# Two-layer modulated network: gated linear recurrence, global and window attention, feed-forward

A Trainium2 kernel in Tile, and a series of changes to it. Each change is traced through the code, then its result is given.

Each of two layers normalises the residual, projects it, runs a bidirectional gated linear recurrence, global attention and window attention, then an output projection and a gated feed-forward block. TensorE multiplies operands split into `hi` and `lo` parts, with ScalarE, VectorE and GpSimd doing the splits, evacuations and elementwise work. SBUF tiles are placed at fixed byte offsets, so many names share bytes: weights pass through a six-slot ring (`wslot`) behind a two-slot raw ring, and the recurrence, the queries and the keys reuse regions based at `X0`, `H0` and `A0`. PSUM is eight one-bank tiles handed out in rings by `bank`. Tracked accesses in code order set the semaphores, while a generator, `prep_all`, interleaves the preparation of later attention units with the main loop of the current one.

## The inputs

The reference program's inputs, by name, type and shape:

~~~text
x: float32 [1, 1024, 1024]
c: float32 [1, 1024]
ctx: float32 [1, 256, 1024]
c_ctx: float32 [1024]
w_mod: float32 [2, 1024, 6144]
b_mod: float32 [2, 6144]
norm1_g: float32 [2, 1024]
w_in: float32 [2, 1024, 2048]
lru_conv_w: float32 [2, 4, 512]
lru_conv_b: float32 [2, 512]
lru_w_a: float32 [2, 2, 8, 64, 64]
lru_b_a: float32 [2, 2, 512]
lru_w_x: float32 [2, 2, 8, 64, 64]
lru_b_x: float32 [2, 2, 512]
lru_lam: float32 [2, 2, 512]
ga_q_norm_g: float32 [2, 64]
ga_k_norm_g: float32 [2, 64]
wa_sink: float32 [2, 4]
w_out: float32 [2, 1024, 1024]
norm2_g: float32 [2, 1024]
w_up: float32 [2, 1024, 5632]
ffn_conv_w: float32 [2, 3, 5632]
ffn_conv_b: float32 [2, 5632]
w_down: float32 [2, 2816, 1024]
final_norm_g: float32 [1024]
~~~

## The kernel

This version passes the check below. Parts that the changes do not touch are left out, as marked.

~~~python
import math
from contextlib import ExitStack
from itertools import chain
import numpy as np
import concourse.bass as bass
import concourse.tile as tile
from concourse import mybir
F32 = mybir.dt.float32
F32R = mybir.dt.float32r
BF16 = mybir.dt.bfloat16
AF = mybir.ActivationFunctionType
OP = mybir.AluOpType
AX = mybir.AxisListType
P = 128
D = 1024
KT = D // P
SEQ = 1024
CTX = 256
TOK = SEQ + CTX
DEPTH = 2
HD = 64
DFF = 2816
NH = DFF // P
EPS = 1e-6
CHUNKS = {"c": (0, CTX), "A": (CTX, 512), "B": (CTX + 512, 512), "B0": (CTX + 512, 256), "B1": (CTX + 768, 256)}
PAD = 1288
PC, PL = 2, 260
NROW = 116
O_N1, O_N2, O_CW, O_CB, O_BA, O_BX, O_LAM, O_BM, O_FG = 0, 8, 16, 32, 36, 44, 52, 60, 108
SB0 = 16640
SB_END = 229368
HI_M, HI_V, LO_M, LO_V = 1, (), 4, (0,)
POOL_STAT = (3,)
class Region:
    def __init__(self, b, base, size):
        self.b, self.base, self.size, self.at = b, base, size, 0
    def take(self, name, shape, dtype=F32):
        t = self.b.sb(name, shape, dtype, self.base + self.at)
        n = int(np.prod(shape[1:])) * (2 if dtype == BF16 else 4)
        self.at += (n + 31) // 32 * 32
        assert self.at <= self.size, (name, self.at, self.size)
        return t
class Builder:
    def __init__(self, tc, io):
        self.tc, self.nc, self.io = tc, tc.nc, io
        self.n = 0
        self.ps_i = {}
    def sb(self, name, shape, dtype, off):
        self.n += 1
        return self.nc.alloc_sbuf_tensor_at(f"{name}_{self.n}", list(shape), dtype, offset=off).ap()
    def bank(self, ring):
        i = self.ps_i.get(ring, 0)
        self.ps_i[ring] = i + 1
        return self.banks[ring[i % len(ring)]]
    def act(self, out, in_, func=AF.Copy, **kw):
        return self.nc.scalar.activation(out, in_, func, **kw)
    def mm(self, out, lhsT, rhs, start, stop):
        return self.nc.tensor.matmul(out, lhsT, rhs, start=start, stop=stop)
    def tr(self, out, in_, n=P):
        return self.nc.tensor.transpose(out, in_, self.ident[:n, :n])
    def stt(self, out, in0, scalar, in1, op0, op1, eng=None):
        return (eng or self.nc.vector).scalar_tensor_tensor(out, in0, scalar, in1, op0=op0, op1=op1)
    def split(self, hi, lo, src, pool_lo=False):
        self.act(hi, src)
        if pool_lo:
            self.nc.gpsimd.tensor_tensor(lo, src, hi.bitcast(F32), op=OP.subtract)
        else:
            self.nc.vector.tensor_sub(lo, src, hi.bitcast(F32))
    def gemm(self, out, terms):
        n = len(terms) * 3
        i = 0
        for (wh, wl), (xh, xl) in terms:
            for a, b in ((wh, xh), (wh, xl), (wl, xh)):
                self.mm(out, a, b, i == 0, i == n - 1)
                i += 1
    def layout(self):
        at = SB0
        def reg(size):
            nonlocal at
            r = Region(self, at, size)
            at += size
            return r
# ... lines 83 to 92 left out
    def wslot(self, off=None):
        if off is None:
            off = self.W0 + (self.w_i % 6) * 4096
            self.w_i += 1
        return self.sb("w", [P, 1024], F32R, off)
    def rawslot(self):
        t = self.sb("raw", [P, 1024], F32, self.R0 + (self.r_i % 2) * 4096)
        self.r_i += 1
        return t
    def weight(self, src, kk, n, offs=(None, None), pool_lo=True):
        raw = self.rawslot()
        self.nc.sync.dma_start(raw.rearrange("p (k n) -> p k n", k=kk), src)
        hi, lo = self.wslot(offs[0]), self.wslot(offs[1])
        self.split(hi, lo, raw, pool_lo=pool_lo)
        return hi.rearrange("p (k n) -> p k n", k=kk), lo.rearrange("p (k n) -> p k n", k=kk)
    def xtile(self, k, ch):
        if ch == "c":
            t = self.sb("ac", [P, 2, CTX], F32R, self.A0 + (32 + k) * 2048)
            return t[:, 0], t[:, 1]
        i = (0 if ch == "A" else 16) + 2 * k
        return tuple(self.sb("a", [P, 512], F32R, self.A0 + (i + j) * 2048) for j in range(2))
    def xlo(self, k, ch):
        if ch == "c":
            return self.A0 + (32 + k) * 2048 + 1024
        return self.A0 + ((0 if ch == "A" else 16) + 2 * k + 1) * 2048
    def new_x(self, chunks):
        return {ch: [self.xtile(k, ch) for k in range(KT)] for ch in chunks}
# ... lines 120 to 165 left out
    def htiles(self):
        return [self.sb("h", [P, TOK], F32, self.H0 + k * 5120) for k in range(KT)]
    def params_early(self):
        nc, io = self.nc, self.io
        craw = self.sb("craw", [16, P], F32, self.X0 + 4096)
        nc.sync.dma_start(craw[0:8], io["c"][0].rearrange("(k p) -> k p", p=P))
        nc.sync.dma_start(craw[8:16], io["c_ctx"].rearrange("(k p) -> k p", p=P))
        ps = self.bank((6,))
        self.tr(ps[:, :16], craw, 16)
        nc.vector.memset(self.cond, 0.0)
        self.act(self.cond[:, :, 0:2], ps[:, :16].rearrange("p (c k) -> p k c", c=2), AF.Silu)
# ... lines 177 to 232 left out
    def mod_step(self, l, step, raw=None):
# ... lines 234 to 247 left out
        nc.vector.tensor_copy(s, self.mod_ps[:, :256])
        ps = self.bank((6,))
        for f in range(2):
            self.tr(ps[:, f * P:(f + 1) * P], s[:, f * P:(f + 1) * P])
        v = ps[:, :256].rearrange("p (f g c) -> p c g f", f=2, g=4)
        bm = self.pcol[l][:, O_BM + 8 * j:O_BM + 8 * j + 8].rearrange("p (g f) -> p g f", f=2)
        for c in range(2):
            nc.vector.tensor_tensor(self.mod[l][:, j, c].rearrange("p (g f) -> p g f", f=2), v[:, c], bm,
                                    op=OP.add)
        if j in (1, 4):
            w = 0 if j == 1 else 1
            g = self.pcol[l][:, (O_N1, O_N2)[w]:(O_N1, O_N2)[w] + 8]
            for c in range(2):
                self.stt(self.gs[l][:, w, c], self.mod[l][:, j, c], 1.0, g, OP.add, OP.mult)
    def rstd_from(self, out, v, t):
        nc = self.nc
        self.act(out, v, AF.Sqrt)
        nc.vector.reciprocal(out, out)
        nc.vector.tensor_tensor(t, out, out, op=OP.mult)
        nc.vector.tensor_tensor(t, t, v, op=OP.mult)
        nc.vector.tensor_scalar(t, t, -0.5, 1.5, op0=OP.mult, op1=OP.add)
        nc.vector.tensor_tensor(out, out, t, op=OP.mult)
    def stats_add(self, ch, k):
        nc = self.nc
        c0, n = CHUNKS[ch]
        src = self.h[k][:, c0:c0 + n]
        if k < 2:
            acc = self.sb("acc", [P, n], F32, self.T0 + 2048 * k)
            self.act(acc, src, AF.Square)
            self.acc = [acc] if k == 0 else self.acc + [acc]
        else:
            z = k in POOL_STAT
            sq = self.sb("sq", [P, n], F32, self.T0 + 2048 * (2 + k % 3))
            self.act(sq, src, AF.Square)
            (nc.gpsimd if z else nc.vector).tensor_tensor(self.acc[z], self.acc[z], sq, op=OP.add)
    def stats_fin(self, ch):
        nc = self.nc
        n = CHUNKS[ch][1]
        nb = n // P
        ps = self.bank((6,))
        for b in range(nb):
            for z in range(2):
                self.mm(ps[:, b:b + 1], self.acc[z][:, b * P:(b + 1) * P], self.ones, z == 0, z == 1)
        s = self.small[{"A": 0, "B": 1, "c": 2, "B0": 1, "B1": 2}[ch]]
        v, y, t = s[:, 0:nb], s[:, 8:8 + nb], s[:, 16:16 + nb]
        nc.vector.tensor_scalar(v, ps[:, :nb], 1.0 / D, EPS, op0=OP.mult, op1=OP.add)
        self.rstd_from(y, v, t)
        return y
    def norm_apply(self, l, w, ch, x, y):
        nc = self.nc
        c0, n = CHUNKS[ch]
        c = 1 if ch == "c" else 0
        bc = self.bank((4, 5))
        for b in range(n // P):
            self.tr(bc[:, b * P:(b + 1) * P], y[:, b:b + 1].to_broadcast([P, P]))
        for k in range(KT):
# ... lines 304 to 307 left out
            if k in (2, 5):
                self.act(t, t, AF.Identity, bias=sh)
                self.act(hi, t)
                nc.gpsimd.tensor_tensor(lo, t, hi.bitcast(F32), op=OP.subtract)
                continue
            self.act(hi, t, AF.Identity, bias=sh)
            self.stt(lo, t, sh, hi.bitcast(F32), OP.add, OP.subtract)
    def stats(self, ch):
        for k in range(KT):
            self.stats_add(ch, k)
        return self.stats_fin(ch)
    def norm(self, l, w, ch, x):
        self.norm_apply(l, w, ch, x, self.stats(ch))
    def load_bd(self, l):
        nc = self.nc
        bd = self.sb("bd", [P, 2, 2, 4, P], F32, self.H0 + 6 * 5120)
        nc.gpsimd.memset(bd, 0.0)
        for a, name in ((0, "lru_w_a"), (1, "lru_w_x")):
            for o in range(2):
                for d in range(2):
                    src = self.io[name][l, d].rearrange("(t o) c e -> o c t e", o=2)[o]
                    nc.sync.dma_start(bd[64 * o:64 * o + 64, a, d, :, 64 * o:64 * o + 64], src)
        self.bd = bd
    def proj(self, l, i, ch, x, w, ring):
        n = CHUNKS[ch][1]
        ps = self.bank(ring)
        self.gemm(ps[:, :n], [((w[0][:, k], w[1][:, k]), x[ch][k]) for k in range(KT)])
        return i, ch, ps[:, :n]
    def lru_evac(self, l, i, ch, ps):
        ct, gate = divmod(i, 2)
        c0, n = CHUNKS[ch]
        if not gate:
            r = self.lru_raw(ct)
            p0 = PC if ch == "c" else PL + c0 - CTX
            self.act(r[:, p0:p0 + n], ps)
        else:
            self.act(self.lru_gate(ct)[:, c0:c0 + n], ps, AF.Gelu_apprx_tanh)
    def lslot(self, i, w=TOK):
        return self.sb("lru", [P, w], F32, self.X0 + i * 5120 + (32 if i else 0))
    def lru_raw(self, ct):
        if ct not in self.raws:
            r = self.raws[ct] = self.lslot(0, PAD)
            for a, b in ((0, 2), (258, 260), (1284, 1286)):
                self.nc.gpsimd.memset(r[:, a:b], 0.0)
        return self.raws[ct]
    def lru_gate(self, ct):
        if ct not in self.gates:
            self.gates[ct] = self.lslot(2)
        return self.gates[ct]
    def lru_conv(self, l, ct):
        pc = self.pcol[l]
        r = self.raws[ct]
        u = self.lslot(1)
        cw = lambda i: pc[:, O_CW + 4 * i + ct:O_CW + 4 * i + ct + 1]
        for p0, c0, n in ((PC, 0, CTX), (PL, CTX, SEQ)):
            self.act(u[:, c0:c0 + n], r[:, p0:p0 + n], AF.Identity, bias=pc[:, O_CB + ct:O_CB + ct + 1],
                     scale=cw(2))
            for i, s in ((0, -2), (1, -1), (3, 1)):
                self.stt(u[:, c0:c0 + n], r[:, p0 + s:p0 + s + n], cw(i), u[:, c0:c0 + n], OP.mult, OP.add)
        return u
    def lru(self, l, ct, u):
        nc = self.nc
        lc = self.lcol[:, l]
        hs = []
        for d in range(2):
            j = 4 * d + ct
            A, B, C = (self.lslot(3 + (self.lru_i + q) % 4) for q in range(3))
            self.lru_i += 3
            for dst, a in ((A, 0), (B, 1)):
                for ch in ("c", "A", "B"):
                    c0, n = CHUNKS[ch]
                    ps = self.bank((4, 5))
                    self.mm(ps[:, :n], self.bd[:, a, d, ct], u[:, c0:c0 + n], True, True)
                    self.act(dst[:, c0:c0 + n], ps[:, :n], AF.Tanh, scale=0.5, bias=lc[:, a, j:j + 1])
            self.act(C, A, AF.Tanh, scale=lc[:, 2, j:j + 1], bias=lc[:, 2, j:j + 1])
            self.act(A, A, AF.Exp, scale=lc[:, 3, j:j + 1], bias=lc[:, 3, j:j + 1])
            self.stt(C, A, 1.0, C, OP.add, OP.mult)
            nc.vector.tensor_scalar(A, C, -1.0, 1.0, op0=OP.mult, op1=OP.add)
            self.stt(C, A, 1.0, C, OP.add, OP.mult)
            self.act(C, C, AF.Sqrt, scale=0.25)
            self.stt(B, B, 1.0, u, OP.add, OP.mult)
            nc.vector.tensor_tensor(B, B, C, op=OP.mult)
            scan = nc.vector.tensor_tensor_scan
            if d == 0:
                scan(C, A, B, 0.0, OP.mult, OP.add)
            else:
                scan(C[:, :CTX][:, ::-1], A[:, :CTX][:, ::-1], B[:, :CTX][:, ::-1], 0.0, OP.mult, OP.add)
                scan(C[:, CTX:][:, ::-1], A[:, CTX:][:, ::-1], B[:, CTX:][:, ::-1], C[:, 0:1], OP.mult, OP.add)
            hs.append(C)
        self.hs = hs
    def lru_out(self, l, ct):
        nc = self.nc
        c0 = 0 if l < DEPTH - 1 else CTX
        hs = self.hs
        y = self.sb("ya", [P, TOK], F32, self.H0 + ct * 5120)
        nc.vector.tensor_add(y[:, c0:], hs[0][:, c0:], hs[1][:, c0:])
        nc.vector.tensor_mul(y[:, c0:], y[:, c0:], self.gates[ct][:, c0:])
        self.ya[ct] = y
    def lru_weight(self, l, i):
        win = self.io["w_in"][l].rearrange("(k p) n -> p k n", p=P)
        c = (i % 2) * 512 + (i // 2) * P
        return self.weight(win[:, :, c:c + P], 8, P)
    def first_weights(self, l):
        return {i: self.lru_weight(l, i) for i in range(3)}
    def in_proj(self, l, x, wc, fillers):
        nc, io = self.nc, self.io
        need = l < DEPTH - 1
        win = io["w_in"][l].rearrange("(k p) n -> p k n", p=P)
        self.raws, self.gates, self.ya, self.lru_i = {}, {}, {}, 0
        self.load_bd(l)
        wp = {}
        def load(grp):
            ex = {1: (self.X0, self.X0 + 35872), 3: (self.X0 + 10240, self.X0 + 14336)}
            wp[grp] = [self.weight(win[:, 4 * q:4 * q + 4, 1024 + 256 * grp:1280 + 256 * grp], 4, 256,
                                   ex[grp] if q and grp in ex else (None, None), pool_lo=grp != 1)
                       for q in range(2)]
        done = set()
        for ct in range(4):
            for i in (2 * ct, 2 * ct + 1):
                if i not in wc:
                    wc[i] = self.lru_weight(l, i)
                if i == 7:
                    load(0)
                for ch in ("A", "B", "c"):
                    if ch == "c" and i % 2 and not need:
                        continue
                    for i2 in ((0, 1, 2) if (i, ch) == (0, "A") else (i,)):
                        if (i2, ch) not in done:
                            done.add((i2, ch))
                            ps = self.proj(l, i2, ch, x, wc[i2], (5,) if (ct, i2) == (0, 2) else (0, 1, 2, 3))
                            if (ct, i2) == (0, 2):
                                late = ps
                            else:
                                self.lru_evac(l, *ps)
                    if ch != "B":
                        next(fillers, None)
                if i % 2 == 0:
                    u = self.lru_conv(l, ct)
                    if ct == 0:
                        self.lru_evac(l, *late)
                    self.lru(l, ct, u)
            self.lru_out(l, ct)
        hs = lambda i, shape: self.sb("gq", shape, F32, self.H0 + i * 5120)
        self.gq = [hs(4, [P, 5, 256]), hs(5, [P, 5, 256])]
        self.gk, self.gv = hs(6, [P, 10, P]), hs(7, [P, 10, P])
        for grp in range(4):
            if grp < 3:
                load(grp + 1)
            else:
                self.attention_begin(l)
            for tt in range(10):
                if tt < 2 and not need and grp in (0, 2):
                    continue
                ch = "c" if tt < 2 else "A" if tt < 6 else "B"
                o = (tt if tt < 2 else (tt - 2) % 4) * P
                ps = self.bank((0, 1, 2, 3))[:, :256]
                i = 0
                for k in range(KT):
                    ah, al = (z[:, o:o + P] for z in x[ch][k])
                    wh, wl = (z[:, k % 4] for z in wp[grp][k // 4])
                    for a, b in ((ah, wh), (ah, wl), (al, wh)):
                        self.mm(ps, a, b, i == 0, i == 23)
                        i += 1
                if grp == 0:
                    self.act(self.gq[tt // 5][:, tt % 5], ps)
                    if tt % 2:
                        next(fillers, None)
                elif grp == 1:
                    self.act(self.gk[:, tt], ps[:, :P])
                    self.act(self.gv[:, tt], ps[:, P:])
                else:
                    st = self.sb("st", [P, 256], F32, self.MS0 + 1024 * (tt % 2))
                    self.act(st, ps)
                    nc.sync.dma_start(self.wsp[grp - 2, tt], st)
                if tt % 2:
                    next(fillers, None)
            if grp == 1:
                self.global_qk(l)
        for _ in fillers:
            pass
    def rms_heads(self, l):
        nc = self.nc
        need = l < DEPTH - 1
        ss = self.small[2]
        sets = [(self.gq[t // 5][:, t % 5:t % 5 + n], 4, 4 * t, n) for t, n in ((0, 2), (2, 2), (4, 1), (5, 2), (7, 2), (9, 1))]
        if not need:
            sets = sets[1:]
        sets += [(self.gk[:, t:t + n], 2, 40 + 2 * t, n) for t, n in ((0, 4), (4, 4), (8, 2))]
        for i, (x, nh, o, n) in enumerate(sets):
            m = n * nh
            sq = self.sb("sq", [P, 512], F32, self.RT + 2048 * (i % self.RN))
            self.act(sq[:, :m * HD].rearrange("p (a b) -> p a b", a=n), x, AF.Square)
            nc.vector.reduce_sum(ss[:, o:o + m], sq[:, :m * HD].rearrange("p (a b) -> p a b", b=HD), axis=AX.X)
        o = 0 if need else 8
# ... lines 502 to 511 left out
    def global_qk(self, l):
        self.RT, self.RN = self.X0 + 7 * 5120 + 32, 2
        self.rms_heads(l)
        qs = [(self.gq[t // 5][:, t % 5:t % 5 + n], t, n) for t, n in ((2, 2), (4, 1), (5, 2), (7, 2), (9, 1))]
        self.apply_rope([(self.gk[:, 2:6], 2, 4), (self.gk[:, 6:10], 6, 4)], 2)
        self.apply_rope(qs, 4)
    def apply_rope(self, xs, nh):
        nc = self.nc
        i = 0
        for x, t, n in xs:
# ... lines 522 to 528 left out
            nc.vector.tensor_tensor(b[:, :, :, 32:], xv[:, :, :, :32], bc(tab[:, :, 1, 32:], 32), op=OP.mult)
            nc.vector.tensor_tensor(xv, a, b, op=OP.add)
            i += 1
    def kv_prep(self, g, K, V, idx):
        nc = self.nc
        ko = self.AT + 2 * 5120 * (idx % 2)
        vo = (self.AT + 4 * 5120, self.A0 + 12 * 2048, self.AT + 4 * 5120, self.H0 + 6 * 5120)[idx]
        KA, KB = (self.sb("K", [P, TOK], F32R, ko + 5120 * j) for j in range(2))
        Vt = self.sb("V", [P, 1920], F32R, vo)
        nc.vector.tensor_scalar(KB[64:72], self.kone[64:72], -1.0, None, op0=OP.mult)
        for t, n in ((0, 4), (4, 4), (8, 2)):
            hl = self.tt2()[:, :n * P].rearrange("p (a b d) -> p a b d", a=n, b=2)
            src = K[:, t:t + n, g * HD:(g + 1) * HD]
            self.split(hl[:, :, 0], hl[:, :, 1], src)
            ps = self.bank((6,))
            for i in range(n):
                self.tr(ps[:, i * P:(i + 1) * P], hl[:, i].bitcast(F32).rearrange("p b d -> p (b d)"))
            self.act(KA[:, t * P:(t + n) * P], ps[:, :n * P])
            nc.vector.tensor_copy(KB[0:64, t * P:(t + n) * P], ps[0:64, :n * P])
            yield
        v1 = Vt[:, :1280].rearrange("p (t c d) -> p t c d", t=10, c=2)
        nc.vector.tensor_scalar(v1[:, :, 1], self.kone[:, :640].rearrange("p (t d) -> p t d", d=HD), 1.0, None,
                                op0=OP.mult)
        vh, vl = v1[:, :, 0], Vt[:, 1280:].rearrange("p (t d) -> p t d", d=HD)
# ... lines 553 to 555 left out
    def tt2(self, dtype=F32R):
        self.t2_i += 1
        return self.sb("t2", [P, 512], dtype, self.TT + 2048 * (self.t2_i % 2))
    def prologue(self, l, kind, g, q, ctxq, unit):
        nc = self.nc
        KA = unit["kv"][0]
        win = kind == "w"
        i = self.u_i % 3
        self.u_i += 1
        qo = self.QQ + 4096 * i if i < 2 else self.H0 + 4 * 5120 if win else self.A0 + 28 * 2048
        QA, QB = (self.sb("Q", [P, 4, P], F32R, qo + 2048 * j) for j in range(2))
        Q = self.gq if kind == "g" else self.wq
        hl = self.tt2().rearrange("p (h b c d) -> p h b c d", h=2, b=2, c=2)
        for b in range(2):
            tt = b if ctxq else 2 + 2 * q + b
            src = Q[tt // 5][:, tt % 5, g * P:(g + 1) * P].rearrange("p (h d) -> p h d", h=2)
            self.act(hl[:, :, b, 0], src, AF.Copy, scale=0.125)
            self.stt(hl[:, :, b, 1], src, 0.125, hl[:, :, b, 0].bitcast(F32), OP.mult, OP.subtract)
        yield
        ps = self.bank((6,))
        for h in range(2):
            for b in range(2):
                self.tr(ps[:, (2 * h + b) * P:(2 * h + b + 1) * P],
                        hl[:, h, b].bitcast(F32).rearrange("p c d -> p (c d)"))
        fl = lambda z: z.rearrange("p a b -> p (a b)")
        self.act(fl(QA)[0:64], ps[0:64])
        nc.vector.tensor_copy(fl(QA)[64:128], ps[0:64])
        self.act(fl(QB)[0:64], ps[64:128])
        yield
        mt = self.mt[i]
        nkb = 1 if ctxq else 3 if not win else 2
        for h in range(2):
            for b in range(2):
                u = 2 * h + b
                if ctxq:
                    segs = [(0, CTX, [])]
                elif not win:
                    segs = [(CTX, 512, []), (CTX + 512, 512, []), (0, CTX, [])]
                else:
                    j = 2 * q + b
                    lo, hi = max(j - 1, 0), min(j + 1, 7)
                    mk = []
                    if j > 0:
                        mk.append((0, 3))
                    if j < 7:
                        mk.append(((hi - lo) * P, 0))
                    segs = [(CTX + lo * P, (hi - lo + 1) * P, mk), (0, CTX, [])]
                for s, (c0, n, mk) in enumerate(segs):
                    ps = self.bank((4, 7))
                    self.mm(ps[:, :n], QA[:, u], KA[:, c0:c0 + n], True, not mk)
                    for z, (o, w) in enumerate(mk):
                        self.mm(ps[:, o:o + P], self.identb, self.masks[:, w], False, z == len(mk) - 1)
                    nc.vector.reduce_max(mt[:, 4 * s + u:4 * s + u + 1], ps[:, :n], axis=AX.X)
                yield
        m = mt[:, 0:4]
        for s in range(1, nkb):
            nc.vector.tensor_tensor(m, m, mt[:, 4 * s:4 * s + 4], op=OP.max)
        if win:
            sk = self.sink[l][:, 2 * g:2 * g + 2].unsqueeze(2).to_broadcast([P, 2, 2])
            v = lambda z: z.rearrange("p (h b) -> p h b", h=2)
            nc.vector.tensor_tensor(v(m), v(m), sk, op=OP.max)
            e = mt[:, 12:16]
            nc.vector.tensor_tensor(v(e), sk, v(m), op=OP.subtract)
            self.act(e, e, AF.Exp)
            unit["e"] = e
        mr = self.mr[i]
        nc.vector.tensor_copy(mr[:, :, 0], m)
        nc.vector.tensor_tensor(mr[:, :, 1], m, mr[:, :, 0].bitcast(F32), op=OP.subtract)
        ps = self.bank((6,))
        self.tr(ps[0:8, :P], mr.bitcast(F32).rearrange("p u c -> p (u c)"))
        nc.vector.tensor_tensor(QB[64:72], ps[0:8, :P].unsqueeze(1).to_broadcast([8, 4, P]),
                                self.bm[0:8].unsqueeze(2).to_broadcast([8, 4, P]), op=OP.mult)
        unit["Q"] = (QA, QB)
        yield
    def main(self, l, kind, g, q, ctxq, unit, mix, tick):
        nc = self.nc
        KA, KB, Vt = unit["kv"]
        QA, QB = unit["Q"]
        win = kind == "w"
        fl = lambda z: z.rearrange("p a b -> p (a b)")
        kts = [(0, None), (1, None)]
        if not ctxq and not win:
            kts += [(2 + i, None) for i in range(8)]
        elif not ctxq:
            j = 2 * q
            kts += [(2 + j, 1), (3 + j, 2)]
# ... lines 642 to 645 left out
        O = self.bank((5,))
        nk = len(kts)
        for i, (kt, mk) in enumerate(kts):
            st = self.bank((0, 1, 2, 3))
            cols = slice(kt * P, (kt + 1) * P)
            self.mm(st, KA[:, cols], fl(QA), True, False)
            self.mm(st, KB[0:72, cols], fl(QB)[0:72], False, mk is None)
            sv = st.rearrange("p (h b c) -> p h b c", h=2, b=2)
            if mk in (0, 3):
                w = self.masks[:, 0:2] if mk == 0 else self.masks[:, 2:4]
                self.mm(sv, self.identb, w.unsqueeze(1).to_broadcast([P, 2, 2, P]), False, True)
            elif mk is not None:
                b, w = (1, 0) if mk == 1 else (0, 3)
# ... lines 659 to 673 left out
            vl = Vt[:, 1280 + kt * HD:1280 + (kt + 1) * HD]
            self.mm(O, one, ph, i == 0, False)
            if i == 0 and win:
                for u in range(4):
                    self.mm(O[64:128, u * P:(u + 1) * P], unit["e"][:, u:u + 1].to_broadcast([P, HD]), self.ident,
                            False, False)
            self.mm(O[0:64], vl, ph, False, False)
            self.mm(O, one, pl, False, i == nk - 1)
            tick(nk - 1 - i)
        R = self.sb("R", [P, 256], F32, self.RY)
# ... lines 684 to 695 left out
    def attention_begin(self, l):
        need = l < DEPTH - 1
        a = self.X0
        self.AT = a
        self.QQ = a + 4 * 5120 + 7680
        self.TT = self.QQ + 4 * 2048
        assert self.TT + 2 * 2048 <= SB_END
        self.RY = self.MS0
        self.PP = self.W0
        self.kone = self.ones.to_broadcast([P, TOK])
        self.t2_i = self.u_i = self.p_i = 0
        self.kvs = []
        self.units = []
        for kind in ("g", "w"):
            for g in range(2):
                qq = [(q, False) for q in range(4)]
                if need:
                    qq.insert(1, (0, True))
                self.units += [(kind, g, q, c) for q, c in qq]
        self.state = []
        self.preps = self.prep_all(l)
        self.ready = 0
        while self.ready < 1:
            next(self.preps)
    def prep_all(self, l):
        for un in self.units:
            kind, g, q, c = un
            idx = 2 * (kind == "w") + g
            if len(self.kvs) <= idx:
                K, V = (self.gk, self.gv) if kind == "g" else (self.wk, self.wv)
                yield from self.kv_prep(g, K, V, idx)
            unit = {"kv": self.kvs[idx]}
            self.state.append(unit)
            yield from self.prologue(l, kind, g, q, c, unit)
            self.ready += 1
            yield
    def attention(self, l, mix):
        units = self.units
        self.RT, self.RN = self.A0 + 30 * 2048, 2
        side = iter(())
        steps = 9
        def tick(left):
            i = self.cur
            next(side, None)
            if self.ready >= min(i + 3, len(units)):
                return
            need = (i + 2 - self.ready) * steps - self.done
            if i + 2 < len(units) and units[i + 1][:2] != units[i][:2]:
                need += 4
            for _ in range(max(3, -(-need // (left + 1)))):
                if self.ready >= min(i + 3, len(units)):
                    return
                r = self.ready
                with self.tc.high_priority(200):
                    next(self.preps, None)
                self.done = 0 if self.ready > r else self.done + 1
        self.done = 0
        for i, un in enumerate(units):
            self.cur = i
            while self.ready <= i:
                next(self.preps)
                self.done = 0
            self.main(l, *un, self.state[i], mix, tick)
            if i < 4:
                self.mix_lru(l, i, mix)
            if i == 4:
                side = self.load_window(l)
            if i == len(units) // 2 - 3:
                for _ in side:
                    pass
    def mix_lru(self, l, ct, mix):
        for ch in mix:
            c0, n = CHUNKS[ch]
            hi, lo = mix[ch][ct]
            self.split(hi, lo, self.ya[ct][:, c0:c0 + n])
    def load_window(self, l):
        nc = self.nc
        need = l < DEPTH - 1
        hs = lambda i, shape: self.sb("wq", shape, F32, self.H0 + i * 5120)
        self.wq = [hs(0, [P, 5, 256]), hs(1, [P, 5, 256])]
        self.wk, self.wv = hs(2, [P, 10, P]), hs(3, [P, 10, P])
        q0 = 0 if need else 2
        nc.sync.dma_start(self.wk, self.wsp[1, :, :, 0:P].rearrange("t p n -> p t n"))
        nc.sync.dma_start(self.wv, self.wsp[1, :, :, P:].rearrange("t p n -> p t n"))
        nc.sync.dma_start(self.wq[0][:, q0:], self.wsp[0, q0:5].rearrange("t p n -> p t n"))
        nc.sync.dma_start(self.wq[1], self.wsp[0, 5:].rearrange("t p n -> p t n"))
        yield
        for w in ((self.wk[:, 2:6], 2, 4), (self.wk[:, 6:10], 6, 4)):
# ... lines 784 to 788 left out
    def out_proj(self, l, mix, chunks):
        nc, io = self.nc, self.io
        wout = io["w_out"][l].rearrange("(k p) n -> p k n", p=P)
        c0 = 0 if "c" in chunks else CTX
        self.h = self.htiles()
        for k in range(KT):
            nc.sync.dma_start(self.h[k][:, c0:], self.hsp[k][:, c0:])
        def one(n, ch, w):
            c0, m = CHUNKS[ch]
            ps = self.bank((0, 1, 2, 3))[:, :m]
            self.gemm(ps, [((w[0][:, k], w[1][:, k]), mix[ch][k]) for k in range(KT)])
            hv = self.h[n][:, c0:c0 + m]
            self.stt(hv, ps, self.mod[l][:, 2, 1 if ch == "c" else 0, n:n + 1], hv, OP.mult, OP.add)
# ... lines 802 to 813 left out
    def ffn(self, l, x, chunks, fillers):
# ... lines 815 to 819 left out
        X = self.X0
# ... lines 821 to 828 left out
        def fetch(j, z):
            if z < 2:
                t = z * NH + j
                return self.weight(wup[:, :, t * P:(t + 1) * P], 8, P)
            raw = self.rawslot()
            nc.sync.dma_start(raw, wdn[j * P:(j + 1) * P, :])
            hi, lo = self.wslot(), self.wslot()
            self.split(hi, lo, raw, pool_lo=True)
            return hi, lo
# ... lines 838 to 842 left out
        def weights(j, z):
            i = stages.index((j, z))
            for s in stages[i:i + 2]:
                if s not in got:
                    got[s] = fetch(*s)
            return got[j, z]
        def up(j, z):
            wh, wl = weights(j, z)
            for ch in order:
                c0, n = CHUNKS[ch]
                ps = self.bank((0, 1, 2, 3))[:, :n]
                self.gemm(ps, [((wh[:, k], wl[:, k]), x[ch][k]) for k in range(KT)])
                p0 = PC if ch == "c" else PL + c0 - CTX
                self.act(raws[z][:, p0:p0 + n], ps)
        def conv(j, z):
# ... lines 858 to 872 left out
            ys[j] = (yh, yl)
        def add(ps, n, ch):
            c0, m = CHUNKS[ch]
            hv = self.h[n][:, c0:c0 + m]
            self.stt(hv, ps, self.mod[l][:, 5, 1 if ch == "c" else 0, n:n + 1], hv, OP.mult, OP.add)
        def term(j, n, ch):
            c0, m = CHUNKS[ch]
            p0 = PC if ch == "c" else PL + c0 - CTX
            hi, lo = got[j, 2]
            yh, yl = ys[j]
            return (hi[:, n * P:(n + 1) * P], lo[:, n * P:(n + 1) * P]), (yh[:, p0:p0 + m], yl[:, p0:p0 + m])
        def down(js, parts, ring, after=None):
            for j in js:
                weights(j, 2)
            for ch in parts:
                for n in range(KT):
                    ps = self.bank(ring)[:, :CHUNKS[ch][1]]
                    self.gemm(ps, [term(j, n, ch) for j in js])
                    add(ps, n, ch)
                if after is not None:
                    after(ch)
        for j in range(NH):
# ... lines 895 to 899 left out
            if 0 < j < NH - 2:
                for _ in range(2):
                    next(fillers, None)
                down((j - 1,), order, (4, 5, 6))
            if j == NH - 2:
                for _ in fillers:
                    pass
            if j < NH - 1:
                conv(j, 1)
        down((NH - 3,), order, (0, 1, 2, 3, 4, 5))
        return lambda after: down((NH - 2, NH - 1), order if cs else ("A", "B0", "B1"), (0, 1, 2, 3), after)
    def final(self, ch):
        nc = self.nc
        c0, n = CHUNKS[ch]
        t0 = c0 // P - 2
        fg = self.pcol[0]
        hg = []
        for k in range(KT):
            self.stats_add(ch, k)
            t = self.sb("hg", [P, 512], F32, self.A0 + 2048 * (k + (0 if ch == "A" else 8)) + (1024 if ch == "B1" else 0))
            t = t[:, :n]
            self.act(t, self.h[k][:, c0:c0 + n], AF.Copy, scale=fg[:, O_FG + k:O_FG + k + 1])
            hg.append(t)
        out = [self.sb("ot", [P, D], F32, self.A0 + 2048 * (16 + 2 * (t0 + b))) for b in range(n // P)]
        for half in range(2):
            for b in range(n // P):
                ps = self.bank((4, 5, 7))
                for q in range(4):
                    self.tr(ps[:, q * P:(q + 1) * P], hg[4 * half + q][:, b * P:(b + 1) * P])
                self.act(out[b][:, half * 512:half * 512 + 512], ps)
        y = self.stats_fin(ch)
        for b in range(n // P):
            o = out[b]
            nc.vector.tensor_scalar(o, o, y[:, b:b + 1], None, op0=OP.mult)
            r0 = c0 - CTX + b * P
            nc.sync.dma_start(self.io["out"][0, r0:r0 + P, :], o)
    def build(self, ctx):
        tc, nc, io = self.tc, self.nc, self.io
        pp = ctx.enter_context(tc.tile_pool(name="ps", bufs=1, space=bass.MemoryType.PSUM))
        self.banks = [pp.tile([P, 512], F32, name=f"bank{i}", tag=f"bank{i}") for i in range(8)]
        self.hsp = nc.dram_tensor("h_spill", [KT, P, TOK], F32).ap()
        self.wsp = nc.dram_tensor("w_spill", [2, 10, P, 256], F32).ap()
# ... lines 942 to 946 left out
        assert self.rc.at <= self.rc.size, self.rc.at
        self.T0 = self.X0 + 30944
        self.params_early()
        self.h = self.htiles()
# ... lines 951 to 953 left out
        for s in range(16):
            if s == 7:
                for _ in range(4):
                    next(loads, None)
            next(loads, None)
            next(loads, None)
            self.mod_step(0, s, self.sb("mraw", [P, 1024], F32, self.X0 + 8704 + 4096 * (s % 5)))
            if s == 11:
                self.lru_cols(0)
        for _ in loads:
            pass
        self.lru_cols(1)
        first = self.first_weights(0)
# ... lines 967 to 1009 left out
_INS = ["x", "c", "ctx", "c_ctx", "w_mod", "b_mod", "norm1_g", "w_in", "lru_conv_w", "lru_conv_b", "lru_w_a",
        "lru_b_a", "lru_w_x", "lru_b_x", "lru_lam", "ga_q_norm_g", "ga_k_norm_g", "wa_sink", "w_out", "norm2_g",
        "w_up", "ffn_conv_w", "ffn_conv_b", "w_down", "final_norm_g"]
def kernel(**inputs):
# ... lines 1014 to 1017 left out
    for name, a in [(n, inputs[n]) for n in _INS] + list(host_constants().items()):
        a = np.ascontiguousarray(a)
        arrays[f"in_{name}"] = a
        io[name] = nc.dram_tensor(f"in_{name}", a.shape, mybir.dt.from_np(a.dtype), kind="ExternalInput").ap()
    io["out"] = nc.dram_tensor("out_0", (1, SEQ, D), F32, kind="ExternalOutput").ap()
# ... lines 1023 to 1027 left out
~~~

## The check

Each version is built for the chip and then run in the instruction-level simulator with its race detector on. The run must end, and the outputs must be finite and agree with the reference within bounds. A version can fail by a data race (a PSUM bank conflict among them), a semaphore race, a deadlock, NaN or inf, wrong values, a read of memory that it has not written, or a refusal by the build. The simulator fills memory that was never written with NaN and refuses most reads of bytes that still belong to an earlier tile. Tile gives a tile its slot at its first write; tiles of one tag take their slots in the order in which the code first writes them, while other ready work may be reordered; a deadlock over slots is found when the kernel is built.

## Change 1, to the kernel above

~~~diff
--- before.py
+++ after.py
@@ -704,6 +704,7 @@
         self.PP = self.W0
         self.kone = self.ones.to_broadcast([P, TOK])
         self.t2_i = self.u_i = self.p_i = 0
+        self.pend = iter(())
         self.kvs = []
         self.units = []
         for kind in ("g", "w"):
@@ -742,7 +743,7 @@
             need = (i + 2 - self.ready) * steps - self.done
             if i + 2 < len(units) and units[i + 1][:2] != units[i][:2]:
                 need += 4
-            for _ in range(max(3, -(-need // (left + 1)))):
+            for _ in range(max(2, -(-need // (left + 1)))):
                 if self.ready >= min(i + 3, len(units)):
                     return
                 r = self.ready
@@ -763,6 +764,8 @@
             if i == len(units) // 2 - 3:
                 for _ in side:
                     pass
+        for _ in self.pend:
+            pass
     def mix_lru(self, l, ct, mix):
         for ch in mix:
             c0, n = CHUNKS[ch]
~~~

The change lowers the least number of preparation steps that `tick` takes per key tile from three to two, and adds an empty iterator `self.pend` that `attention` drains after its last unit. Two things are to be checked: whether each unit's `kv` and `Q` entries are complete before `main` reads them, and whether `self.pend` is set before the drain and holds no work needed earlier.

`prep_all` builds each unit with `"kv": self.kvs[idx]`, after `kv_prep` has finished for that head, and runs `prologue`, whose last assignment is `unit["Q"] = (QA, QB)`. Only then comes `self.ready += 1`. `attention` calls `main` for unit i behind `while self.ready <= i:`, which takes steps of `self.preps` until that unit's prologue has returned. Two is therefore only a least pace: the ten key tiles of a global unit with sequence queries offer at least twenty steps, and the `while` loop supplies any that are still lacking.

In the other direction `tick` returns once `self.ready >= min(i + 3, len(units))`. Units i, i+1 and i+2 are the most that live together, and `self.u_i % 3` gives them three separate `Q`, `mt` and `mr` tiles. The lower pace moves no preparation ahead of this limit.

`attention_begin` sets `self.pend = iter(())` before it makes the units that `attention` walks. The drain after the last unit takes from the iterator of an empty tuple, runs zero times and emits no instruction, so no unit depends on it.

Verdict: it passes the check.

Result: the version passed the check.

## Change 2, to the kernel above

~~~diff
--- before.py
+++ after.py
@@ -441,6 +441,8 @@
                                 self.lru_evac(l, *ps)
                     if ch != "B":
                         next(fillers, None)
+                if i == 6:
+                    load(0)
                 if i % 2 == 0:
                     u = self.lru_conv(l, ct)
                     if ct == 0:
~~~

The change adds a call of `load(0)` after the projections of column 6 and keeps the call made at column 7. Two things are to be checked: whether `wc[7]` and the final `wp[0]` stay whole in the six-slot `wslot` ring until their matmuls read them, and whether the further advance of `w_i` and `r_i` leaves every later weight tile clear of live ones.

Each `weight` call without offsets takes two slots. Counted from `wc[0]`, columns 0 to 6 take slots 0 to 13, which puts `wc[6]` in ring slots 0 and 1. The added `load(0)` takes 14 to 17, ring slots 2 to 5, which held `wc[4]` and `wc[5]`, both projected by then. `wc[7]` takes 18 and 19, ring slots 0 and 1, after column 6's matmuls. The second `load(0)` takes 20 to 23, ring slots 2 to 5. It covers the first `wp[0]`, whose dictionary entry it replaces before any matmul reads it, and leaves `wc[7]` whole for column 7.

At group 0 `load(1)` takes 24 and 25, ring slots 0 and 1, where `wc[7]` is finished; its other half goes to `ex[1]`. The final `wp[0]` stays in slots 2 to 5. `load(2)` reuses those after group 0's matmuls, and `load(3)` reuses 0 and 1 after group 1's. `r_i` advances by two, so its parity returns. `w_i` is turned by four, and a ring tile still lasts until six further slots are taken.

Verdict: it passes the check.

Result: the version passed the check.

## Change 3, to the kernel above

~~~diff
--- before.py
+++ after.py
@@ -426,8 +426,6 @@
             for i in (2 * ct, 2 * ct + 1):
                 if i not in wc:
                     wc[i] = self.lru_weight(l, i)
-                if i == 7:
-                    load(0)
                 for ch in ("A", "B", "c"):
                     if ch == "c" and i % 2 and not need:
                         continue
@@ -441,6 +439,8 @@
                                 self.lru_evac(l, *ps)
                     if ch != "B":
                         next(fillers, None)
+                if i == 6:
+                    load(0)
                 if i % 2 == 0:
                     u = self.lru_conv(l, ct)
                     if ct == 0:
@@ -920,16 +920,17 @@
             t = t[:, :n]
             self.act(t, self.h[k][:, c0:c0 + n], AF.Copy, scale=fg[:, O_FG + k:O_FG + k + 1])
             hg.append(t)
-        out = [self.sb("ot", [P, D], F32, self.A0 + 2048 * (16 + 2 * (t0 + b))) for b in range(n // P)]
+        pss = {}
         for half in range(2):
             for b in range(n // P):
-                ps = self.bank((4, 5, 7))
+                ps = pss[b, half] = self.bank((4, 5, 7))
                 for q in range(4):
                     self.tr(ps[:, q * P:(q + 1) * P], hg[4 * half + q][:, b * P:(b + 1) * P])
-                self.act(out[b][:, half * 512:half * 512 + 512], ps)
+                o = self.sb("ot", [P, D], F32, self.A0 + 2048 * (16 + 2 * (t0 + b)))
+                self.act(o[:, half * 512:half * 512 + 512], ps)
         y = self.stats_fin(ch)
         for b in range(n // P):
-            o = out[b]
+            o = self.sb("ot", [P, D], F32, self.A0 + 2048 * (16 + 2 * (t0 + b)))
             nc.vector.tensor_scalar(o, o, y[:, b:b + 1], None, op0=OP.mult)
             r0 = c0 - CTX + b * P
             nc.sync.dma_start(self.io["out"][0, r0:r0 + P, :], o)
~~~

The change moves `load(0)` from before column 7's projections to after column 6's, and makes `final` name its `ot` tiles anew at each use. Two things are to be checked: whether the `wslot` slots given to `wp[0]` are not rewritten before group 0's matmuls read them, and whether all `ot` tiles of one block name the same bytes and are ordered by their accesses.

Each `weight` call without offsets takes two of six slots. Counted from `wc[0]`, column 6's weight takes 12 and 13, ring slots 0 and 1. `load(0)` now follows and takes 14 to 17: `wp[0][0]` lies in ring slots 2 and 3, `wp[0][1]` in 4 and 5. Column 7 then takes 18 and 19 for `wc[7]`, ring slots 0 and 1.

The group loop opens with `load(grp + 1)`, ahead of the group's matmuls. For group 0 this is `load(1)`, whose first half takes 20 and 21: ring slots 2 and 3, the bytes of `wp[0][0]`. Its splits write group 1's weights there. The first matmul of group 0 then reads `wp[0][0]`'s `hi` tile at k = 0 under its old name, from bytes that a later `w` tile has taken. On a chip the query projection would use the wrong weights for k = 0 to 3.

In `final` every `ot` name of a block has the same offset; two `act` calls fill its halves, and `tensor_scalar` follows in code order. That function scales the finished residual into `out`, long after layer 0's group 0, where the version stops.

Verdict: it reads memory that it has not written, or goes out of bounds.

Result: the version read memory that it had not written, or went out of bounds.

~~~text
RuntimeError: Attempt to read data for sbuf tensor w_231_1600 (id: 236) accessed memory that's potentially conflicting with
  - w_256_1777 (line 50, 
~~~

## Change 4, to the kernel above

~~~diff
--- before.py
+++ after.py
@@ -276,18 +276,21 @@
             self.act(acc, src, AF.Square)
             self.acc = [acc] if k == 0 else self.acc + [acc]
         else:
-            z = k in POOL_STAT
             sq = self.sb("sq", [P, n], F32, self.T0 + 2048 * (2 + k % 3))
             self.act(sq, src, AF.Square)
-            (nc.gpsimd if z else nc.vector).tensor_tensor(self.acc[z], self.acc[z], sq, op=OP.add)
+            if k == 3:
+                nc.gpsimd.tensor_tensor(self.acc[1], self.acc[1], sq, op=OP.add)
+            else:
+                nc.vector.tensor_add(self.acc[0], self.acc[0], sq)
+            if k == 6:
+                nc.vector.tensor_add(self.acc[0], self.acc[0], self.acc[1])
     def stats_fin(self, ch):
         nc = self.nc
         n = CHUNKS[ch][1]
         nb = n // P
         ps = self.bank((6,))
         for b in range(nb):
-            for z in range(2):
-                self.mm(ps[:, b:b + 1], self.acc[z][:, b * P:(b + 1) * P], self.ones, z == 0, z == 1)
+            self.mm(ps[:, b:b + 1], self.acc[0][:, b * P:(b + 1) * P], self.ones, True, True)
         s = self.small[{"A": 0, "B": 1, "c": 2, "B0": 1, "B1": 2}[ch]]
         v, y, t = s[:, 0:nb], s[:, 8:8 + nb], s[:, 16:16 + nb]
         nc.vector.tensor_scalar(v, ps[:, :nb], 1.0 / D, EPS, op0=OP.mult, op1=OP.add)
@@ -403,17 +406,22 @@
         nc.vector.tensor_add(y[:, c0:], hs[0][:, c0:], hs[1][:, c0:])
         nc.vector.tensor_mul(y[:, c0:], y[:, c0:], self.gates[ct][:, c0:])
         self.ya[ct] = y
-    def lru_weight(self, l, i):
+    def lru_weight(self, l, i, pool_lo=True):
         win = self.io["w_in"][l].rearrange("(k p) n -> p k n", p=P)
         c = (i % 2) * 512 + (i // 2) * P
-        return self.weight(win[:, :, c:c + P], 8, P)
+        return self.weight(win[:, :, c:c + P], 8, P, pool_lo=pool_lo)
     def first_weights(self, l):
-        return {i: self.lru_weight(l, i) for i in range(3)}
+        return {i: self.lru_weight(l, i, i > 0) for i in range(3)}
     def in_proj(self, l, x, wc, fillers):
         nc, io = self.nc, self.io
         need = l < DEPTH - 1
         win = io["w_in"][l].rearrange("(k p) n -> p k n", p=P)
         self.raws, self.gates, self.ya, self.lru_i = {}, {}, {}, 0
+        def save(ks):
+            c0 = 0 if need else CTX
+            for k in ks:
+                nc.sync.dma_start(self.hsp[k][:, c0:], self.h[k][:, c0:])
+        save((6, 7))
         self.load_bd(l)
         wp = {}
         def load(grp):
~~~

The change folds `acc[1]` into `acc[0]` before a single matmul per block, splits one first weight on another engine, and stores `h[6]` and `h[7]` to `hsp` ahead of `load_bd`. Two things are to be checked: whether `acc[0]` holds all eight squares when `stats_fin` reads it, and whether `h[6]` and `h[7]` still hold the residual when `save` reads them.

`stats_add` squares k = 0 into `acc[0]` and k = 1 into `acc[1]`. GpSimd adds k = 3 into `acc[1]`; VectorE adds k = 2, 4, 5, 6 and 7 into `acc[0]`. At k = 6, after that block's own add, `nc.vector.tensor_add(self.acc[0], self.acc[0], self.acc[1])` brings in squares 1 and 3, and its tracked read of `acc[1]` waits for GpSimd's write. `stats` and `final` walk `range(KT)` upward, so k = 7 comes last and `acc[0]` holds all eight. Each column b is then a closed group of one matmul. The next start clears the bank's written bits but not its data, as the Trainium skill's page "PSUM — Partial Sum Buffer" states, so finished columns stay.

`save((6, 7))` stands before `self.load_bd(l)` and is the first thing `in_proj` issues. `bd` is 2·2·4·128 fp32 values, 8192 bytes, at `self.H0 + 6 * 5120`: all 5120 bytes of `h[6]` and 3072 of `h[7]`. Its memset overwrites what the two DMAs read and is ordered behind them. `save` therefore reads the same `self.h` tiles that `stats_add` squared.

Verdict: it passes the check.

Result: the version passed the check.

## Change 5, to the kernel above

~~~diff
--- before.py
+++ after.py
@@ -332,7 +332,7 @@
         n = CHUNKS[ch][1]
         ps = self.bank(ring)
         self.gemm(ps[:, :n], [((w[0][:, k], w[1][:, k]), x[ch][k]) for k in range(KT)])
-        return i, ch, ps[:, :n]
+        self.lru_evac(l, i, ch, ps[:, :n])
     def lru_evac(self, l, i, ch, ps):
         ct, gate = divmod(i, 2)
         c0, n = CHUNKS[ch]
@@ -354,8 +354,10 @@
         if ct not in self.gates:
             self.gates[ct] = self.lslot(2)
         return self.gates[ct]
-    def lru_conv(self, l, ct):
-        pc = self.pcol[l]
+    def lru(self, l, ct):
+        nc = self.nc
+        need = l < DEPTH - 1
+        pc, lc = self.pcol[l], self.lcol[:, l]
         r = self.raws[ct]
         u = self.lslot(1)
         cw = lambda i: pc[:, O_CW + 4 * i + ct:O_CW + 4 * i + ct + 1]
@@ -364,10 +366,6 @@
                      scale=cw(2))
             for i, s in ((0, -2), (1, -1), (3, 1)):
                 self.stt(u[:, c0:c0 + n], r[:, p0 + s:p0 + s + n], cw(i), u[:, c0:c0 + n], OP.mult, OP.add)
-        return u
-    def lru(self, l, ct, u):
-        nc = self.nc
-        lc = self.lcol[:, l]
         hs = []
         for d in range(2):
             j = 4 * d + ct
@@ -394,11 +392,7 @@
                 scan(C[:, :CTX][:, ::-1], A[:, :CTX][:, ::-1], B[:, :CTX][:, ::-1], 0.0, OP.mult, OP.add)
                 scan(C[:, CTX:][:, ::-1], A[:, CTX:][:, ::-1], B[:, CTX:][:, ::-1], C[:, 0:1], OP.mult, OP.add)
             hs.append(C)
-        self.hs = hs
-    def lru_out(self, l, ct):
-        nc = self.nc
-        c0 = 0 if l < DEPTH - 1 else CTX
-        hs = self.hs
+        c0 = 0 if need else CTX
         y = self.sb("ya", [P, TOK], F32, self.H0 + ct * 5120)
         nc.vector.tensor_add(y[:, c0:], hs[0][:, c0:], hs[1][:, c0:])
         nc.vector.tensor_mul(y[:, c0:], y[:, c0:], self.gates[ct][:, c0:])
@@ -415,45 +409,27 @@
         win = io["w_in"][l].rearrange("(k p) n -> p k n", p=P)
         self.raws, self.gates, self.ya, self.lru_i = {}, {}, {}, 0
         self.load_bd(l)
-        wp = {}
-        def load(grp):
-            ex = {1: (self.X0, self.X0 + 35872), 3: (self.X0 + 10240, self.X0 + 14336)}
-            wp[grp] = [self.weight(win[:, 4 * q:4 * q + 4, 1024 + 256 * grp:1280 + 256 * grp], 4, 256,
-                                   ex[grp] if q and grp in ex else (None, None), pool_lo=grp != 1)
-                       for q in range(2)]
-        done = set()
         for ct in range(4):
-            for i in (2 * ct, 2 * ct + 1):
-                if i not in wc:
-                    wc[i] = self.lru_weight(l, i)
-                if i == 7:
-                    load(0)
-                for ch in ("A", "B", "c"):
-                    if ch == "c" and i % 2 and not need:
-                        continue
-                    for i2 in ((0, 1, 2) if (i, ch) == (0, "A") else (i,)):
-                        if (i2, ch) not in done:
-                            done.add((i2, ch))
-                            ps = self.proj(l, i2, ch, x, wc[i2], (5,) if (ct, i2) == (0, 2) else (0, 1, 2, 3))
-                            if (ct, i2) == (0, 2):
-                                late = ps
-                            else:
-                                self.lru_evac(l, *ps)
-                    if ch != "B":
-                        next(fillers, None)
-                if i % 2 == 0:
-                    u = self.lru_conv(l, ct)
-                    if ct == 0:
-                        self.lru_evac(l, *late)
-                    self.lru(l, ct, u)
-            self.lru_out(l, ct)
+            for ch in ("A", "B", "c"):
+                cols = [2 * ct, 2 * ct + 1]
+                if not need and ch == "c":
+                    cols.pop()
+                if ch == "A" and ct < 2:
+                    cols = ([0, 1, 2], [3])[ct]
+                for i in cols:
+                    if i not in wc:
+                        wc[i] = self.lru_weight(l, i)
+                    self.proj(l, i, ch, x, wc[i], (5,) if (ct, i) == (0, 2) else (0, 1, 2, 3))
+                next(fillers, None)
+            self.lru(l, ct)
         hs = lambda i, shape: self.sb("gq", shape, F32, self.H0 + i * 5120)
         self.gq = [hs(4, [P, 5, 256]), hs(5, [P, 5, 256])]
         self.gk, self.gv = hs(6, [P, 10, P]), hs(7, [P, 10, P])
         for grp in range(4):
-            if grp < 3:
-                load(grp + 1)
-            else:
+            wp = [self.weight(win[:, 4 * q:4 * q + 4, 1024 + 256 * grp:1280 + 256 * grp], 4, 256,
+                              pool_lo=False)
+                  for q in range(2)]
+            if grp == 3:
                 self.attention_begin(l)
             for tt in range(10):
                 if tt < 2 and not need and grp in (0, 2):
@@ -464,7 +440,7 @@
                 i = 0
                 for k in range(KT):
                     ah, al = (z[:, o:o + P] for z in x[ch][k])
-                    wh, wl = (z[:, k % 4] for z in wp[grp][k // 4])
+                    wh, wl = (z[:, k % 4] for z in wp[k // 4])
                     for a, b in ((ah, wh), (ah, wl), (al, wh)):
                         self.mm(ps, a, b, i == 0, i == 23)
                         i += 1
@@ -920,16 +896,17 @@
             t = t[:, :n]
             self.act(t, self.h[k][:, c0:c0 + n], AF.Copy, scale=fg[:, O_FG + k:O_FG + k + 1])
             hg.append(t)
-        out = [self.sb("ot", [P, D], F32, self.A0 + 2048 * (16 + 2 * (t0 + b))) for b in range(n // P)]
+        pss = {}
         for half in range(2):
             for b in range(n // P):
-                ps = self.bank((4, 5, 7))
+                ps = pss[b, half] = self.bank((4, 5, 7))
                 for q in range(4):
                     self.tr(ps[:, q * P:(q + 1) * P], hg[4 * half + q][:, b * P:(b + 1) * P])
-                self.act(out[b][:, half * 512:half * 512 + 512], ps)
+                o = self.sb("ot", [P, D], F32, self.A0 + 2048 * (16 + 2 * (t0 + b)))
+                self.act(o[:, half * 512:half * 512 + 512], ps)
         y = self.stats_fin(ch)
         for b in range(n // P):
-            o = out[b]
+            o = self.sb("ot", [P, D], F32, self.A0 + 2048 * (16 + 2 * (t0 + b)))
             nc.vector.tensor_scalar(o, o, y[:, b:b + 1], None, op0=OP.mult)
             r0 = c0 - CTX + b * P
             nc.sync.dma_start(self.io["out"][0, r0:r0 + P, :], o)
~~~

The change evacuates each projection inside `proj`, merges the convolution and output into `lru`, reorders the column loop, loads each group's weights at its start, and renames `ot` tiles in `final`. Two things are to be checked: whether `lslot(0)` holds only column 0's values until the convolution of `raws[0]` reads them, and whether each `wc` weight stays whole in the `wslot` ring until its last projection.

With ct = 0 and chunk "A", `cols` is `[0, 1, 2]`, and `proj` now evacuates each result at once. Column 0 makes `raws[0]` by `self.lslot(0, PAD)` and fills columns 260 to 771. Column 1 goes to `lslot(2)`. Column 2 has `divmod(2, 2)` = (1, 0), so `lru_raw(1)` also calls `self.lslot(0, PAD)`: the same offset `self.X0`. It sets the pads at 0, 258 and 1284 and writes 260 to 771 over column 0's values.

Chunks "B" and "c" then fill only 772 to 1283 and 2 to 257 through `raws[0]`. `lru(l, 0)` reads `raws[0]` next: the context pass with `s` = -2 takes columns 0 to 255, whose first two were last written as `raws[1]`, and the second pass reads 260 to 771, which hold column 2. These bytes belong to another `lru` tile, and on a chip the convolution would mix in another channel block.

The weights stay whole: `wc[3]` replaces `wc[0]` after its last projection, `wc[4]` and `wc[5]` replace 1 and 2, and `wc[6]` and `wc[7]` replace 3 and 4. The break is the convolution's read.

Verdict: it reads memory that it has not written, or goes out of bounds.

Result: the version read memory that it had not written, or went out of bounds.

~~~text
RuntimeError: Attempt to read data for sbuf tensor lru_172_781 (id: 177) accessed memory that's potentially conflicting with
  - lru_174_836 (line 50, 
~~~

## Change 6, to the kernel above

~~~diff
--- before.py
+++ after.py
@@ -540,7 +540,7 @@
             hl = self.tt2()[:, :n * P].rearrange("p (a b d) -> p a b d", a=n, b=2)
             src = K[:, t:t + n, g * HD:(g + 1) * HD]
             self.split(hl[:, :, 0], hl[:, :, 1], src)
-            ps = self.bank((6,))
+            ps = self.bank((6, 7))
             for i in range(n):
                 self.tr(ps[:, i * P:(i + 1) * P], hl[:, i].bitcast(F32).rearrange("p b d -> p (b d)"))
             self.act(KA[:, t * P:(t + n) * P], ps[:, :n * P])
@@ -572,7 +572,7 @@
             self.act(hl[:, :, b, 0], src, AF.Copy, scale=0.125)
             self.stt(hl[:, :, b, 1], src, 0.125, hl[:, :, b, 0].bitcast(F32), OP.mult, OP.subtract)
         yield
-        ps = self.bank((6,))
+        ps = self.bank((6, 7))
         for h in range(2):
             for b in range(2):
                 self.tr(ps[:, (2 * h + b) * P:(2 * h + b + 1) * P],
@@ -601,7 +601,7 @@
                         mk.append(((hi - lo) * P, 0))
                     segs = [(CTX + lo * P, (hi - lo + 1) * P, mk), (0, CTX, [])]
                 for s, (c0, n, mk) in enumerate(segs):
-                    ps = self.bank((4, 7))
+                    ps = self.bank((6, 7))
                     self.mm(ps[:, :n], QA[:, u], KA[:, c0:c0 + n], True, not mk)
                     for z, (o, w) in enumerate(mk):
                         self.mm(ps[:, o:o + P], self.identb, self.masks[:, w], False, z == len(mk) - 1)
@@ -621,7 +621,7 @@
         mr = self.mr[i]
         nc.vector.tensor_copy(mr[:, :, 0], m)
         nc.vector.tensor_tensor(mr[:, :, 1], m, mr[:, :, 0].bitcast(F32), op=OP.subtract)
-        ps = self.bank((6,))
+        ps = self.bank((6, 7))
         self.tr(ps[0:8, :P], mr.bitcast(F32).rearrange("p u c -> p (u c)"))
         nc.vector.tensor_tensor(QB[64:72], ps[0:8, :P].unsqueeze(1).to_broadcast([8, 4, P]),
                                 self.bm[0:8].unsqueeze(2).to_broadcast([8, 4, P]), op=OP.mult)
~~~

The change makes `kv_prep` and `prologue` take all their PSUM tiles from one ring of banks 6 and 7, in place of bank 6 and the ring of 4 and 7. Two things are to be checked: whether each tile's readers come before the next write of its bank, and whether no other user of banks 6 and 7 holds live data across these writes.

`kv_prep` transposes into its tile, reads it with `self.act(KA[...` and `tensor_copy`, and then yields. In `prologue` the four transposes are followed by three copies, each score segment by its `reduce_max`, and the `mr` transpose by the multiply into `QB`. For a global unit with sequence queries that is 1 + 12 + 1 = 14 tiles, and each one's readers stand in the code before the next `self.bank((6, 7))`. A bank is one tile, so its next write by TensorE is ordered behind them. A window segment's last mask matmul carries stop, so no group is open when the next start clears the bank's bits, the hazard described on the Trainium skill's page "PSUM — Partial Sum Buffer".

`main` keeps `O` in bank 5 across `tick` and takes each `st` from banks 0 to 3. `stats_fin` and `final` read their tiles within their own calls. The kernel above already wrote bank 6 with the prologue's transposes and bank 7 with every second segment. `attention_begin` runs unit 0's `kv_prep` and prologue in one loop with no filler between, and `in_proj` uses up its fillers before it returns. The set of written banks shrinks from 4, 6 and 7 to 6 and 7, and `kv_prep` runs directly before a prologue, so no new bank is touched.

Verdict: it passes the check.

Result: the version passed the check.
